# A change to a kernel

A Trainium2 kernel in Tile for eight cores. Each change is traced through the code before it is run; then its result is given, and at the end why.

## The inputs

From the reference program:

~~~python
D_MODEL = 1024
BATCH = 1
SEQ = 256
DEPTH = 2
D_MIX = 2 * D_MODEL
ATTN_HEAD_DIM = 128
N_ATTN_HEADS = D_MODEL // ATTN_HEAD_DIM
D_ATTN = N_ATTN_HEADS * ATTN_HEAD_DIM
MOBA_BLOCK = 256
MOBA_TOPK = 3
Q_BLOCK = 128
SSD_HEAD_DIM = 64
D_SSD = D_MIX - D_ATTN
N_SSD_HEADS = D_SSD // SSD_HEAD_DIM
SSD_GROUPS = 2
SSD_STATE = 128
SSD_CONV = 4
SSD_CHUNK = 256
D_CONV_CH = D_SSD + 2 * SSD_GROUPS * SSD_STATE
D_IN_PROJ = 4 * D_ATTN + D_SSD + D_CONV_CH + N_SSD_HEADS
SEQ_ALIGN = 256
EPS = 1e-6
kernel_name = "hymba_moba_ssd_hybrid"
_drawn_inputs = setup_float32
def setup_float32(seed: int = 0) -> dict:
    key = jax.random.key(0)
    ks = jax.random.split(key, 13)
    f32 = jnp.float32
    x = jax.random.normal(ks[0], (BATCH, SEQ, D_MODEL), f32)
    ln_w = 1.0 + 0.01 * jax.random.normal(ks[1], (DEPTH, D_MODEL), f32)
    w_in = jax.random.normal(ks[2], (DEPTH, D_MODEL, D_IN_PROJ), f32) * D_MODEL ** -0.5
    q_norm_w = 1.0 + 0.01 * jax.random.normal(ks[3], (DEPTH, ATTN_HEAD_DIM), f32)
    k_norm_w = 1.0 + 0.01 * jax.random.normal(ks[4], (DEPTH, ATTN_HEAD_DIM), f32)
    conv_w = jax.random.normal(ks[5], (DEPTH, SSD_CONV, D_CONV_CH), f32) * SSD_CONV ** -0.5
    conv_b = 0.01 * jax.random.normal(ks[6], (DEPTH, D_CONV_CH), f32)
    dt0 = jnp.exp(jax.random.uniform(ks[7], (DEPTH, N_SSD_HEADS), f32,
                                     minval=float(np.log(1e-3)), maxval=float(np.log(1e-1))))
    dt_bias = dt0 + jnp.log(-jnp.expm1(-dt0))
    a_log = jnp.log(jax.random.uniform(ks[8], (DEPTH, N_SSD_HEADS), f32, minval=1.0, maxval=16.0))
    d_skip = 1.0 + 0.01 * jax.random.normal(ks[9], (DEPTH, N_SSD_HEADS), f32)
    ssd_norm_w = 1.0 + 0.01 * jax.random.normal(ks[10], (DEPTH, D_SSD), f32)
    w_out = jax.random.normal(ks[11], (DEPTH, D_MIX, D_MODEL), f32) * D_MIX ** -0.5
    return {"x": x, "ln_w": ln_w, "w_in": w_in, "q_norm_w": q_norm_w, "k_norm_w": k_norm_w,
            "conv_w": conv_w, "conv_b": conv_b, "dt_bias": dt_bias, "a_log": a_log,
            "d_skip": d_skip, "ssd_norm_w": ssd_norm_w, "w_out": w_out}
def setup_float32(seed=0):
    import zlib
    import numpy as np
    out = dict(_drawn_inputs(seed))
    spreads = {}
    factors = {'ln_w': 4.343,
     'q_norm_w': 8.0,
     'k_norm_w': 8.0,
     'conv_b': 4.821,
     'd_skip': 8.0,
     'ssd_norm_w': 6.874}
    for name, (base, spread) in spreads.items():
        noise = np.random.default_rng([zlib.crc32(name.encode()), seed]).standard_normal(out[name].shape)
        drawn = base * np.exp(spread * noise) if base else spread * noise
        out[name] = __import__('jax').numpy.asarray(drawn.astype(out[name].dtype))
    for name, factor in factors.items():
        out[name] = (out[name] * factor).astype(out[name].dtype)
    return out
def setup_inputs():
    return {k: jnp.asarray(v).astype(jnp.bfloat16) for k, v in setup_float32(0).items()}
~~~

## The kernel

This version passes the check below. Parts that the changes do not touch are left out, as marked.

~~~python
import numpy as np
import ml_dtypes
import concourse.bass as bass
from concourse import mybir
import concourse.tile as tile
BF = mybir.dt.bfloat16
FP16 = mybir.dt.float16
F32 = mybir.dt.float32
AF = mybir.ActivationFunctionType
OP = mybir.AluOpType
AX = mybir.AxisListType
EPS = 1e-6
AXES = ("core_a", "core_b", "hbm")
LNEXP = "natural_log_exp_and_others"
SILU = "silu_and_others"
OV, ODT, OQ, OK, OB, OC, OX, OZ, OG, WC = 0, 128, 130, 258, 386, 514, 642, 770, 898, 1026
def input_shard_spec():
    return {
        "w_out": (None, None, AXES),
        "dt_bias": (None, AXES),
        "a_log": (None, AXES),
        "d_skip": (None, AXES),
        }
def _consts():
    p = np.arange(128)[:, None]
    f = np.arange(128)[None, :]
    m = np.arange(256)[None, :]
    dist = np.where(m <= 128 + p, -(128.0 + p - m), -1e30)
    tri = (p <= f).astype(np.float32)
    ones = np.ones((128, 128), np.float32)
    return np.concatenate([dist, tri, ones, tri], axis=1).astype(ml_dtypes.bfloat16)
def _slopes():
    i = np.eye(128, dtype=np.float32)
    return np.stack([i * 2.0 ** -(c + 1) for c in range(8)]).astype(ml_dtypes.bfloat16)
def _gmean():
    t = np.zeros((128, 2, 128), np.float32)
    t[0:4, 0] = 1.0 / 512
    t[4:8, 1] = 1.0 / 512
    return t.astype(ml_dtypes.bfloat16)
def kernel(tc, ins, outs):
    nc = tc.nc
    PE, DVE, ACT, POOL, SP = nc.tensor, nc.vector, nc.scalar, nc.gpsimd, nc.sync
    ET = mybir.EngineType
    w_in = ins["w_in"]
    cst_d = nc.inline_tensor(_consts(), name="cst_tab")
    sl_d = nc.inline_tensor(_slopes(), name="sl_tab")
    gm_d = nc.inline_tensor(_gmean(), name="gm_tab")
    with tc.sbuf_pool(name="sb", bufs=1) as sb, tc.psum_pool(name="ps", bufs=7) as pp, \
            tc.psum_pool(name="pd", bufs=1) as pd, \
            tc.manual_schedule(engines={ET.Activation, ET.PE, ET.DVE, ET.Pool}):
        def T(shape, dt, name):
            return sb.tile(shape, dt, name=name)
        def PS(name):
            return pp.tile([128, 512], F32, name=name, tag="ps")
        small = pd.tile([128, 512], F32, name="small")
        X = T([128, 2, 1024], BF, "X")
        idt = T([128, 128], BF, "idt")
        cst = T([128, 640], BF, "cst")
        sid = T([128, 128], BF, "sid")
        gmT = T([128, 2, 128], BF, "gmT")
        PR0 = T([8, 128], BF, "PR0")
        PR = T([30, 128], BF, "PR")
        PR2 = T([21, 128], BF, "PR2")
        sv = T([128, 3, 4], BF, "sv")
        W = [T([128, 8, WC], BF, f"W{l}") for l in range(2)]
        Wo = [T([128, 16, 128], BF, f"Wo{l}") for l in range(2)]
        Xown = T([128, 2, 128], BF, "Xown")
        xr = ins["x"][0].rearrange("(t p) d -> p t d", p=128)
        wi = [w_in[l].rearrange("(k p) c -> p k c", p=128) for l in range(2)]
        wor = [ins["w_out"][l].rearrange("(k p) c -> p k c", p=128) for l in range(2)]
        cw = ins["conv_w"].rearrange("l t c -> (l t) c")
        SP.dma_start(out=X[:, 0, :], in_=xr[:, 0, :])
        ACT.dma_start(out=X[:, 1, :], in_=xr[:, 1, :])
        ACT.preload_act_table_set(LNEXP)
        one_t = T([128, 128], BF, "one_t")
        DVE.memset(one_t[:], 1.0)
        POOL.affine_select(idt[:], one_t[:], [[-1, 128]], OP.is_equal, 0.0, base=0, channel_multiplier=1)
        pid = SP.partition_id()
        grp = pid // 4
        gpid = POOL.partition_id()
        ggrp = gpid // 4
        ACT.dma_start(out=PR0[:], in_=ins["ln_w"][0].rearrange("(k p) -> k p", p=128))
        for i, k in enumerate(("dt_bias", "a_log")):
            ACT.dma_start(out=sv[:, i, :], in_=ins[k].rearrange("l h -> (l h)").unsqueeze(0).to_broadcast([128, 4]))
        POOL.dma_start(out=PR[0:8, :], in_=cw[:, 1024:1280][:, bass.ds(ggrp * 128, 128)])
        POOL.dma_start(out=PR[8:16, :], in_=cw[:, 1280:1536][:, bass.ds(ggrp * 128, 128)])
        POOL.dma_start(out=PR[16:24, :], in_=cw[:, bass.ds(gpid * 128, 128)])
        POOL.dma_start(out=PR[24:26, :], in_=ins["conv_b"][:, 1024:1280][:, bass.ds(ggrp * 128, 128)])
        POOL.dma_start(out=PR[26:28, :], in_=ins["conv_b"][:, 1280:1536][:, bass.ds(ggrp * 128, 128)])
        POOL.dma_start(out=PR[28:30, :], in_=ins["conv_b"][:, bass.ds(gpid * 128, 128)])
        POOL.dma_start(out=PR2[0:1, :], in_=ins["ln_w"][1:2, bass.ds(gpid * 128, 128)])
        POOL.dma_start(out=sid[:], in_=sl_d[bass.ds(gpid, 1), :, :].rearrange("o p f -> (o p) f"))
        def load_cols(l, off, col):
            return SP.dma_start(out=W[l][:, :, off:off + 128], in_=wi[l][:, :, col:col + 1024][:, :, bass.ds(pid * 128, 128)])
        def load_bc(l, off, col):
            return SP.dma_start(out=W[l][:, :, off:off + 128], in_=wi[l][:, :, col:col + 256][:, :, bass.ds(grp * 128, 128)])
        def load_dt(l):
            return SP.dma_start(out=W[l][:, :, ODT:ODT + 2], in_=wi[l][:, :, 6656:6672][:, :, bass.ds(pid * 2, 2)])
        load_cols(0, OQ, 0)
        load_dt(0)
        load_cols(0, OK, 1024)
        load_cols(0, OV, 2048)
        SP.dma_start(out=PR2[1:3, :], in_=ins["q_norm_w"][:, :])
        SP.dma_start(out=PR2[3:5, :], in_=ins["k_norm_w"][:, :])
        SP.dma_start(out=PR2[5:21, :], in_=ins["ssd_norm_w"].rearrange("l (k p) -> (l k) p", p=128))
        SP.dma_start(out=cst[:], in_=cst_d[:, :])
        load_bc(0, OB, 6144)
        load_bc(0, OC, 6400)
        SP.dma_start(out=sv[:, 2, :], in_=ins["d_skip"].rearrange("l h -> (l h)").unsqueeze(0).to_broadcast([128, 4]))
        SP.dma_start(out=gmT[:], in_=gm_d[:, :, :])
        load_cols(0, OX, 5120)
        load_cols(0, OZ, 4096)
        load_cols(0, OG, 3072)
        SP.dma_start(out=Wo[0][:, 8:16, :], in_=wor[0][:, 8:16, :])
        SP.dma_start(out=Xown[:], in_=xr[:, :, bass.ds(pid * 128, 128)])
        SP.dma_start(out=Wo[0][:, 0:8, :], in_=wor[0][:, 0:8, :])
        load_cols(1, OQ, 0)
        load_cols(1, OK, 1024)
        load_dt(1)
        ident = idt[:]
        dist = cst[:, 0:256]
        tri1 = cst[:, 256:512]
        mask3 = cst[:, 256:640]
        ones_h = T([128, 512], FP16, "ones_h")
        DVE.memset(ones_h[:], 1.0)
        ones_f = T([128, 1], F32, "ones_f")
# ... lines 127 to 133 left out
        DVE.memset(eps_c[:, 1:2], EPS * EPS)
        e1, e2 = eps_c[:, 0:1], eps_c[:, 1:2]
        def warm(n):
            for _ in range(n):
                PE.matmul(small[:, 0:384], ones_h[:, 0:128], ones_h[:, 0:384], start=True, stop=True)
        up = [T([128, 3, 260], FP16, f"up{l}") for l in range(2)]
        for l in range(2):
            DVE.memset(up[l][:, :, 0:4], 0.0)
        def rsqrt(out, src, bias, scratch, scale=1.0):
            ACT.activation(scratch, src, AF.Ln, bias=bias, scale=scale)
            ACT.activation(out, scratch, AF.Exp, scale=-0.5)
        par = T([128, 51], F32, "par")
# ... lines 146 to 154 left out
        xl0 = T([128, 8, 256], FP16, "xl0")
# ... lines 156 to 175 left out
        def xsrc(k):
            return xps[k // 2][:, (k % 2) * 256:(k % 2) * 256 + 256]
# ... lines 178 to 181 left out
        KORD = (6, 0, 7, 1, 4, 2, 5, 3)
        def xlo(eng, k):
            eng.scalar_tensor_tensor(xl0[:, k, :], xsrc(k), lnw0[:, k:k + 1], xh0[:, k, :], OP.mult, OP.subtract)
        qws = T([128, 2], F32, "qws")
        svf = T([128, 3, 4], F32, "svf")
# ... lines 187 to 189 left out
        ident_f = T([128, 128], F32, "ident_f")
        ident_h = T([128, 128], FP16, "ident_h")
        dgw = [T([128, 12, 128], BF, f"dgw{l}") for l in range(2)]
        dgD = [T([128, 128], BF, f"dgD{l}") for l in range(2)]
        def conv_diag(eng, l, b):
            for t in range(4):
                col = b * 8 + l * 4 + t
                eng.tensor_scalar(dgw[l][:, b * 4 + t, :], ident, par[:, col:col + 1], 1.0, OP.mult, OP.mult)
        def wo_scale(eng, l, ks):
            for k in ks:
                eng.tensor_scalar(Wos[l][:, k, :], Wo[l][:, 8 + k, :], par[:, 35 + 8 * l + k:36 + 8 * l + k], 1.0, OP.mult, OP.mult)
        def skip_diag(l):
            for h in range(2):
                q = slice(h * 64, (h + 1) * 64)
                POOL.tensor_scalar(dgD[l][q, :], idt[q, :], svf[q, 2, l * 2 + h:l * 2 + h + 1], 1.0, OP.mult, OP.mult)
        gY = [T([128, 8, 256], BF, f"gY{l}") for l in range(2)]
        gA = [[T([128, 8, 128], FP16, f"gA{l}{t}") for t in range(2)] for l in range(2)]
        gX = T([128, 8, 256], FP16, "gX")
        gO = [T([128, 8, 128], BF, f"gO{t}") for t in range(2)]
        shared = [t[:] for t in gY + gA[0] + gA[1] + [gX] + gO] + [t[0:8, :] for t in [gS] + gQ]
        class Layer:
            def __init__(s, l, cc, xh):
                s.l, s.cc, s.xh, s.N, s.La, s.dec = l, cc, xh, f"_{l}", {}, {}
                N = s.N
                s.qk = s.vps = s.nps = s.sps = s.xb01 = s.xb2 = None
                s.tile = lambda shape, dt, name: T(shape, dt, name + N)
            def ps(s, attr):
                if getattr(s, attr, None) is None:
                    setattr(s, attr, PS(attr + s.N))
                return getattr(s, attr)
            def proj(s, dst, off, src=None, start=True, stop=True, part=(0, 8)):
                src = s.xh if src is None else src
                for i, k in list(enumerate(KORD))[part[0]:part[1]]:
                    PE.matmul(dst, W[s.l][:, k, off:off + 128], src[:, k, :], start=(start and i == 0),
                              stop=(stop and i == 7), skip_group_check=True)
            def p_v(s, part=(0, 8)):
                v = s.ps("vps")
                for i, k in list(enumerate(KORD))[part[0]:part[1]]:
                    for t in range(2):
                        PE.matmul(v[:, t * 256:t * 256 + 130], s.xh[:, k, t * 128:(t + 1) * 128], W[s.l][:, k, OV:OV + 130],
                                  start=(i == 0 and t == 0), stop=(i == 7), skip_group_check=True)
            def qkp(s, j):
                return s.ps(f"qk{j}")[:, 0:256]
            def p_qk(s, j):
                s.proj(s.qkp(j), (OQ, OK)[j], stop=(s.l == 1))
            def p_q_half(s, t):
                o = slice(t * 128, (t + 1) * 128)
                for i, k in enumerate(KORD):
                    PE.matmul(s.qkp(0)[:, o], W[s.l][:, k, OQ:OQ + 128], s.xh[:, k, o], start=(i == 0 and t == 0),
                              stop=(i == 7), skip_group_check=True)
            def p_lo(s, j):
                s.proj(s.qkp(j), (OQ, OK)[j], xl0, start=False)
            def rstat(s):
                rps = s.ps("rps")
                PE.matmul(rps[:, 0:256], o1k[:, :], gS[:], start=True, stop=True)
                s.r_b = s.tile([128, 256], F32, "r_b")
                s.rc = s.tile([128, 2], F32, "rc")
                rsqrt(s.r_b[:], rps[:, 0:256], e1, s.tile([128, 256], F32, "lr")[:])
                rj = s.tile([128, 2, 128], F32, "rj")
                for t in range(2):
                    DVE.scalar_tensor_tensor(rj[:, t, :], s.r_b[:, t * 128:(t + 1) * 128], 1.0, ident, OP.mult, OP.mult,
                                             accum_out=s.rc[:, t:t + 1])
            def sq(s, j):
                if j == 0:
                    s.sqt = s.tile([128, 512], FP16, "sq")
                    s.rq = s.tile([128, 512], F32, "rq")
                    s.lq = s.tile([128, 512], F32, "lq")
                ACT.activation(s.sqt[:, j * 256:j * 256 + 256], s.qkp(j), AF.Square, scale=float(128 ** -0.5))
            def nmm(s, j):
                n = s.ps(f"nps{j}")[:, 0:256]
                if s.l == 1:
                    PE.matmul(n, epsm[:], gS[:], start=True, stop=False)
                PE.matmul(n, ones_h[:, 0:128], s.sqt[:, j * 256:j * 256 + 256], start=(s.l == 0), stop=True)
            def nln(s, j):
                ACT.activation(s.lq[:, j * 256:j * 256 + 256], s.ps(f"nps{j}")[:, 0:256], AF.Ln, bias=e2 if s.l == 1 else e1)
            def nexp(s, j):
                ACT.activation(s.rq[:, j * 256:j * 256 + 256], s.lq[:, j * 256:j * 256 + 256], AF.Exp, scale=-0.5)
            def nstat(s, j):
                s.nmm(j)
                s.nln(j)
                s.nexp(j)
            def soft1(s):
                l = s.l
                s.u = u = s.tile([128, 2, 2], F32, "u")
                if l == 0:
                    DVE.tensor_tensor(u[:], s.vps[:].rearrange("p (t c) -> p t c", t=2)[:, :, 128:130],
                                      svf[:, 0, 0:2].unsqueeze(1).to_broadcast([128, 2, 2]), OP.add)
                else:
                    for t in range(2):
                        DVE.scalar_tensor_tensor(u[:, t, :], s.vps[:, t * 256 + 128:t * 256 + 130], s.rc[:, t:t + 1],
                                                 svf[:, 0, 2 * l:2 * l + 2], OP.mult, OP.add)
                s.au = au = s.tile([128, 4], F32, "au")
                uf = u[:].rearrange("p t h -> p (t h)")
                DVE.scalar_tensor_tensor(au[:], uf, -1.0, uf, OP.mult, OP.min)
                ACT.activation(au[:], au[:], AF.Exp)
                ACT.activation(au[:], au[:], AF.Ln, bias=ones_f[:, 0:1])
            def soft2(s):
                l, u, au = s.l, s.u, s.au
                s.dt = s.tile([128, 2, 2], F32, "dt")
                uf = u[:].rearrange("p t h -> p (t h)")
                DVE.scalar_tensor_tensor(s.dt[:].rearrange("p t h -> p (t h)"), uf, 0.0, au[:], OP.max, OP.add)
                s.dA = s.tile([128, 2, 2], F32, "dA")
                DVE.scalar_tensor_tensor(s.dA[:], s.dt[:], -1.0, aneg[:, 2 * l:2 * l + 2].unsqueeze(1).to_broadcast([128, 2, 2]),
                                         OP.mult, OP.mult)
            def la(s, h, eng):
                La = s.tile([128, 3, 128], BF, f"La{h}")
                for i, (m, t) in enumerate(((strict[:], 0), (tri1[:, 128:256], 1), (strict[:], 1))):
                    eng.tensor_scalar(La[:, i, :], m, s.dA[:, t, h:h + 1], 1.0, OP.mult, OP.mult)
                s.La[h] = La
            def vcopy(s):
                s.v = s.tile([128, 2, 128], FP16, "v")
                if s.l == 0:
                    ACT.activation(s.v[:], s.vps[:].rearrange("p (t c) -> p t c", t=2)[:, :, 0:128], AF.Copy)
                else:
                    for t in range(2):
                        DVE.tensor_scalar(s.v[:, t, :], s.vps[:, t * 256:t * 256 + 128], s.rc[:, t:t + 1], None, OP.mult)
            def qkn(s, j):
                l = s.l
                t = s.tile([128, 256], F32 if l == 0 else FP16, "qn" if j == 0 else "kn")
                DVE.scalar_tensor_tensor(t[:], s.qkp(j), qws[:, l:l + 1] if j == 0 else par[:, 33 + l:34 + l], s.rq[:, j * 256:j * 256 + 256],
                                         OP.mult, OP.mult)
                if j == 0:
                    s.qn = t
                else:
                    s.kn = t
            def scores(s):
                sp = s.ps("sps")
                PE.matmul(sp[:, 0:256], sid[:], dist, start=True, stop=False, skip_group_check=True)
                PE.matmul(sp[:, 256:384], sid[:], dist[:, 128:256], start=False, stop=False, skip_group_check=True)
                PE.matmul(sp[:, 0:256], s.qn[:, 128:256], s.kn[:], start=False, stop=True, skip_group_check=True)
                PE.matmul(sp[:, 256:384], s.qn[:, 0:128], s.kn[:, 0:128], start=False, stop=True, skip_group_check=True)
            def smax(s):
                s.nm = s.tile([128, 2], F32, "nm")
                s.sm = s.tile([128, 2], F32, "sm")
                s.P = s.tile([128, 384], FP16, "P")
                DVE.tensor_reduce(s.nm[:, 1:2], s.sps[:, 0:256], AX.X, OP.max, negate=True)
                DVE.tensor_reduce(s.nm[:, 0:1], s.sps[:, 256:384], AX.X, OP.max, negate=True)
            def sexp(s):
                ACT.activation(s.P[:, 0:256], s.sps[:, 0:256], AF.Exp, bias=s.nm[:, 1:2], accum_out=s.sm[:, 1:2])
                ACT.activation(s.P[:, 256:384], s.sps[:, 256:384], AF.Exp, bias=s.nm[:, 0:1], accum_out=s.sm[:, 0:1])
            def sdiag(s):
                ri = s.tile([128, 2], F32, "ri")
                DVE.reciprocal(ri[:], s.sm[:])
                s.dg = s.tile([128, 2, 128], FP16, "dg")
                for t in (1, 0):
                    DVE.tensor_scalar(s.dg[:, t, :], ident, ri[:, t:t + 1], 1.0, OP.mult, OP.mult)
            def ptr(s):
                tp = s.ps("tps")
                PE.matmul(tp[:, 128:256], s.P[:, 0:128], s.dg[:, 1, :], start=True, stop=True)
                PE.matmul(tp[:, 256:384], s.P[:, 128:256], s.dg[:, 1, :], start=True, stop=True)
                PE.matmul(tp[:, 0:128], s.P[:, 256:384], s.dg[:, 0, :], start=True, stop=True)
            def ptcopy(s):
                s.PT = s.tile([128, 384], FP16, "PT")
                ACT.activation(s.PT[:], s.tps[:, 0:384], AF.Copy)
            def pv(s):
                o = s.ps("ops")
                PE.matmul(o[:, 0:256], s.v[:, 0, :], s.PT[:, 0:256], start=True, stop=False)
                PE.matmul(o[:, 128:256], s.v[:, 1, :], s.PT[:, 256:384], start=False, stop=True)
            def xbp(s, b):
                return s.ps(f"xb{b}")[:, 0:256]
            def cvp(s, b):
                return s.ps(f"cv{b}")[:, 0:256]
            def p_x(s, b, part=(0, 8)):
                s.proj(s.xbp(b), (OB, OC, OX)[b], part=part)
            def upc(s, b, eng):
                o = up[s.l][:, b, 4:260]
                if s.l == 1:
                    DVE.tensor_tensor(o, s.xbp(b), s.r_b[:], OP.mult)
                elif eng is ACT:
                    ACT.activation(o, s.xbp(b), AF.Copy)
                else:
                    DVE.tensor_copy(o, s.xbp(b))
            def conv(s, b):
                o = s.cvp(b)
                for t in range(4):
                    PE.matmul(o, dgw[s.l][:, b * 4 + t, :], up[s.l][:, b, 1 + t:257 + t], start=(t == 0), stop=(t == 3))
            def csilu(s, b):
                if b == 0:
                    s.xbc = s.tile([128, 3, 256], FP16, "xbc")
                c = 24 + 2 * b + s.l
                ACT.activation(s.xbc[:, b, :], s.cvp(b), AF.Silu, bias=par[:, c:c + 1])
            def decay(s, h):
                gp = s.ps(f"gp{h}")
                La = s.La[h]
                PE.matmul(gp[:, 0:256], La[:, 0, :], tri1, start=True, stop=False, skip_group_check=True)
                PE.matmul(gp[:, 128:256], La[:, 1, :], tri1[:, 0:128], start=False, stop=False, skip_group_check=True)
                PE.matmul(gp[:, 256:384], La[:, 2, :], tri1[:, 0:128], start=False, stop=True, skip_group_check=True)
            def dexp(s, h):
                s.dec[h] = s.tile([128, 384], BF, f"dec{h}")
                ACT.activation(s.dec[h][:], getattr(s, f"gp{h}")[:, 0:384], AF.Exp)
            def cb(s):
                c = s.ps("cbp")
                BT, CT = s.xbc[:, 0, :], s.xbc[:, 1, :]
                PE.matmul(c[:, 0:256], BT[:, 0:128], CT[:, 0:256], start=True, stop=True)
                PE.matmul(c[:, 256:384], BT[:, 128:256], CT[:, 128:256], start=True, stop=True)
            def gt(s):
                s.GT = s.tile([128, 384], BF, "GT")
                DVE.tensor_tensor(s.GT[:], s.cbp[:, 0:384], mask3, OP.mult)
            def mt(s):
                s.MT = [s.tile([128, 384], BF, f"MT{h}") for h in range(2)]
                for h in range(2):
                    DVE.tensor_tensor(s.MT[h][:], s.GT[:], s.dec[h][:], OP.mult)
            def xt(s):
                x = s.ps("xtp")
                for t in range(2):
                    PE.matmul(x[:, t * 128:(t + 1) * 128], s.xbc[:, 2, t * 128:(t + 1) * 128], ident, start=True, stop=True)
            def xdtm(s):
                s.xdt = s.tile([128, 2, 2, 64], BF, "xdt")
                for t in range(2):
                    for h in range(2):
                        o = t * 128 + h * 64
                        ACT.activation(s.xdt[:, t, h, :], s.xtp[:, o:o + 64], AF.Copy, scale=s.dt[:, t, h:h + 1])
            def y(s):
                yp = s.ps("yps")
                PE.matmul(yp[:, 0:256], dgD[s.l][:], s.xbc[:, 2, :], start=True, stop=False, skip_group_check=True)
                for h in range(2):
                    o = slice(h * 64, (h + 1) * 64)
                    PE.matmul(yp[o, 0:256], s.xdt[:, 0, h, :], s.MT[h][:, 0:256], start=False, stop=False, skip_group_check=True)
                    PE.matmul(yp[o, 128:256], s.xdt[:, 1, h, :], s.MT[h][:, 256:384], start=False, stop=True, skip_group_check=True)
            def gzp(s, j):
                return s.ps(f"gz{j}")[:, 0:256]
            def p_g(s, j, part=(0, 8)):
                s.proj(s.gzp(j), (OG, OZ)[j], part=part)
            def gscale(s, j):
                if not hasattr(s, "ghh"):
                    s.ghh = s.tile([128, 2, 256], FP16, "gh")
                DVE.tensor_tensor(s.ghh[:, j, :], s.gzp(j), s.r_b[:], OP.mult)
            def gate(s, j):
                if not hasattr(s, "gs"):
                    s.gs = s.tile([128, 2, 256], FP16, "gs")
                src = s.gzp(j)
                if s.l == 1:
                    src = s.ghh[:, j, :]
                ACT.activation(s.gs[:, j, :], src, AF.Silu)
            def send_y(s, t, step=2):
                l, cc = s.l, s.cc
                o = slice(t * 128, (t + 1) * 128)
                if step != 1:
                    if t == 0:
                        s.yz = s.tile([128, 256], BF, "yz")
                    DVE.tensor_tensor(s.yz[:, o], s.yps[:, o], s.gs[:, 1, o], OP.mult)
                if step != 0:
                    sem = cc.sems[5 * l + t]
                    cc.remote_dma_broadcast_einops(gY[l][:, :, o], s.yz[:, o], remote_sem=sem, repeat="R p f -> S p R f")
                    cc.wait_inc(sem, 16, acquire=[gY[l][:, :, o]])
            def ysq(s):
                s.ysqt = s.tile([128, 256], BF, "ysq")
                DVE.tensor_tensor(s.ysqt[:], s.yz[:], s.yz[:], OP.mult)
                PE.matmul(s.ps("ysp")[0:1, 0:256], ones_b[:], s.ysqt[:], start=True, stop=True)
            def send_q(s):
                l, cc = s.l, s.cc
                yss = s.tile([1, 256], BF, "yss")
                s.yss = DVE.tensor_copy(yss[:], s.ysp[0:1, 0:256])
                cc.remote_dma_broadcast_einops(gQ[l][0:8, :], yss[:], remote_sem=cc.sems[5 * l + 2], repeat="R p f -> S (R p) f")
                cc.wait_inc(cc.sems[5 * l + 2], 16, acquire=[gQ[l][0:8, :]])
            def send_a(s):
                l, cc = s.l, s.cc
                at = s.tile([128, 2, 128], FP16, "at")
                for t in range(2):
                    o = slice(t * 128, (t + 1) * 128)
                    s.ati = DVE.tensor_tensor(at[:, t, :], s.ops[:, o], s.gs[:, 0, o], OP.mult)
                    cc.remote_dma_broadcast_einops(gA[l][t][:], at[:, t, :], remote_sem=cc.sems[5 * l + 3 + t], repeat="R p f -> S p R f")
                for t in range(2):
                    cc.wait_inc(cc.sems[5 * l + 3 + t], 16, acquire=[gA[l][t][:]])
        with tc.collective(replica_groups=[list(range(8))], shared_outs=shared, sems=15) as cc:
            L0 = Layer(0, cc, xh0)
            L0.p_qk(0)
            L0.p_qk(1)
            L0.p_v()
            for k in KORD:
                xlo(DVE, k)
            PE.matmul(small[:, 400:430], PR[:], idt[0:30, 0:30], start=True, stop=True)
            DVE.tensor_copy(svf[:, 0:2, :], sv[:, 0:2, :])
            ACT.activation(aneg[:], svf[:, 1, :], AF.Exp)
            L0.soft1()
            DVE.tensor_copy(par[:, 0:30], small[:, 400:430])
            conv_diag(POOL, 0, 0)
            L0.vcopy()
            DVE.tensor_scalar(strict[:], tri1[:, 0:128], -1.0, 1.0, OP.mult, OP.add)
            L0.soft2()
            L0.p_lo(0)
            L0.sq(0)
            L0.p_lo(1)
            L0.sq(1)
            L0.la(0, POOL)
            L0.la(1, DVE)
            L0.nmm(0)
            PE.matmul(small[:, 432:453], PR2[:], idt[0:21, 0:21], start=True, stop=True)
            L0.p_x(0, (0, 4))
            L0.nmm(1)
            L0.p_x(0, (4, 8))
            L0.nln(0)
            L0.nexp(0)
            L0.nln(1)
            L0.nexp(1)
            DVE.tensor_copy(par[:, 30:51], small[:, 432:453])
            DVE.tensor_scalar(qws[:], par[:, 31:33], float(128 ** -0.5), None, OP.mult)
            conv_diag(DVE, 0, 1)
            L0.qkn(0)
            L0.qkn(1)
            L0.upc(0, DVE)
            L0.decay(1)
            L0.decay(0)
            L0.p_x(1, (0, 4))
            L0.dexp(1)
            L0.dexp(0)
            L0.scores()
            L0.p_x(1, (4, 8))
            L0.smax()
            L0.sexp()
            ACT.preload_act_table_set(SILU)
            conv_diag(POOL, 0, 2)
            DVE.tensor_copy(svf[:, 2, :], sv[:, 2, :])
            skip_diag(0)
            L0.upc(1, DVE)
            L0.conv(0)
            L0.p_x(2)
            L0.conv(1)
            L0.sdiag()
            L0.upc(2, DVE)
            L0.csilu(0)
            L0.csilu(1)
            wo_scale(POOL, 0, range(8))
            L0.p_g(1, (0, 4))
            L0.conv(2)
            L0.ptr()
            L0.cb()
            L0.csilu(2)
            L0.gt()
            L0.ptcopy()
            L0.p_g(1, (4, 6))
            L0.xt()
            L0.p_g(1, (6, 8))
            L0.xdtm()
            L0.mt()
            L0.gate(1)
            L0.pv()
            L0.y()
            L0.p_g(0)
            for t in range(2):
                L0.send_y(t)
# ... lines 531 to 540 left out
            def hold(inst, after):
                tc.add_manual_dep(inst.ins, after.ins.name, mybir.DependencyInfo(mybir.DependencyClass.Sync, mybir.DependencyReason.DATA))
            hold(load_cols(1, OV, 2048), L0.ati)
            opA, opG = [PS("opA0"), PS("opA1")], [PS("opG0"), PS("opG1")]
            for t in range(2):
                PE.matmul(opA[t][:, 0:128], Xown[:, t, :], ident, start=True, stop=False)
            rgp = [PS("rgp0"), PS("rgp1")]
            rg = T([128, 2, 256], F32, "rg")
# ... lines 549 to 552 left out
            def grouped(t):
                for g in range(2):
                    for k in range(4):
                        PE.matmul(opG[t][:, g * 128:(g + 1) * 128], Wos[0][:, 4 * g + k, :], gY[0][:, 4 * g + k, t * 128:(t + 1) * 128],
                                  start=(k == 0), stop=(k == 3))
            def group_rms(t):
                for g in range(2):
                    PE.matmul(rgp[t][:, g * 128:(g + 1) * 128], gmT[:, g, :], gQ[0][:, t * 128:(t + 1) * 128], start=True, stop=True)
                rsqrt(rg[:, t, :], rgp[t][:, 0:256], e1, lg[:, t, :])
# ... lines 562 to 571 left out
            for t in range(2):
                o = slice(t * 128, (t + 1) * 128)
                for k in range(8):
                    PE.matmul(opA[t][:, 0:128], Wo[0][:, k, :], gA[0][t][:, k, :], start=False, stop=False)
                for g in range(2):
                    PE.matmul(opA[t][:, 0:128], ident_h[:], tg[:, t, g * 128:(g + 1) * 128], start=False, stop=(g == 1))
                ACT.activation(xs1[:, t, :], opA[t][:, 0:128], AF.Copy, scale=lw1)
                cc.remote_dma_broadcast_einops(gX[:, :, o], xs1[:, t, :], remote_sem=cc.sems[10 + t], repeat="R p f -> S p R f")
            for t in range(2):
                cc.wait_inc(cc.sems[10 + t], 16, acquire=[gX[:, :, t * 128:(t + 1) * 128]])
            for t in range(2):
                o = slice(t * 128, (t + 1) * 128)
# ... lines 584 to 586 left out
            s1i = DVE.tensor_copy(s1[:], s1p[0:1, 0:256])
            cc.remote_dma_broadcast_einops(gS[0:8, :], s1[:], remote_sem=cc.sems[12], repeat="R p f -> S (R p) f")
            cc.wait_inc(cc.sems[12], 16, acquire=[gS[0:8, :]])
            for ld in ((load_bc, OB, 6144), (load_bc, OC, 6400), (load_cols, OX, 5120), (load_cols, OZ, 4096), (load_cols, OG, 3072)):
                hold(ld[0](1, ld[1], ld[2]), s1i)
            hold(SP.dma_start(out=Wo[1][:], in_=wor[1]), s1i)
            for t in range(2):
                DVE.tensor_copy(x1[:, t * 128:(t + 1) * 128], opA[t][:, 0:128])
            for b in range(3):
                conv_diag(DVE, 1, b)
            skip_diag(1)
            warm(6)
            L1 = Layer(1, cc, gX)
            L1.p_q_half(0)
            L1.p_q_half(1)
            L1.sq(0)
            L1.rstat()
            L1.p_qk(1)
            L1.sq(1)
            L1.nmm(0)
            L1.p_v((0, 4))
            L1.nmm(1)
            L1.nln(0)
            L1.nexp(0)
            L1.nln(1)
            L1.nexp(1)
            L1.p_v((4, 8))
            L1.qkn(0)
            L1.soft1()
            L1.qkn(1)
            L1.soft2()
            L1.la(0, POOL)
            L1.la(1, DVE)
            L1.p_x(0)
            L1.p_x(1, (0, 4))
            L1.scores()
            L1.decay(1)
            L1.dexp(1)
            L1.p_x(1, (4, 8))
            L1.smax()
            L1.sexp()
            L1.decay(0)
            L1.dexp(0)
            ACT.preload_act_table_set(SILU)
            L1.upc(0, DVE)
            L1.upc(1, DVE)
            L1.p_x(2)
            L1.conv(0)
            L1.conv(1)
            L1.sdiag()
            L1.upc(2, DVE)
            L1.vcopy()
            L1.csilu(0)
            L1.csilu(1)
            wo_scale(POOL, 1, range(8))
            L1.conv(2)
            L1.ptr()
            L1.cb()
            L1.csilu(2)
            L1.gt()
            L1.ptcopy()
            L1.p_g(1, (0, 3))
            L1.xt()
            L1.p_g(1, (3, 8))
            L1.xdtm()
            L1.mt()
            L1.gscale(1)
            L1.gate(1)
            L1.pv()
            L1.y()
            L1.p_g(0)
            for t in range(2):
                L1.send_y(t)
# ... lines 660 to 667 left out
            for t in range(2):
                PE.matmul(fA[t][:, 0:128], x1[:, t * 128:(t + 1) * 128], ident_f[:], start=True, stop=False)
            warm(1)
            for t in range(2):
# ... lines 672 to 691 left out
            for t in range(2):
                cc.wait_inc(cc.sems[13 + t], 16, acquire=[gO[t][:]])
        for t in range(2):
            SP.dma_start(out=outs[0][0].rearrange("(t p) d -> p t d", p=128)[:, t, :], in_=gO[t][:].rearrange("p r f -> p (r f)"))
~~~

## The check

Each version is built for the chip and then run in the instruction-level simulator with its race detector on. The run must end, and the outputs must be finite and agree with the reference within bounds. A version can fail by a data race, a semaphore race, a deadlock, NaN or inf, wrong values, a read of memory that it has not written, or a refusal by the build. The simulator fills memory that was never written with NaN and refuses most reads of bytes that still belong to an earlier tile. Tile gives a tile its slot at its first write; tiles of one tag take their slots in the order in which the code first writes them, while other ready work may be reordered; a deadlock over slots is found when the kernel is built. The race detector takes semaphore waits and drains, with what follows from them, as order. Queue order serves between TensorE's matmuls and transposes, except in the row-tile case below; on another engine it does not order a compute instruction's write after an earlier compute instruction's read, whatever the distance. It also counts as data races, when nothing orders them, two engines on one PSUM bank and 32-partition quadrant, reads included; two matmuls from different row tiles of one tiling mode into one bank and quadrant; and two Pool instructions in which different Q7 cores both read or both write the same 16 partitions, the cores being counted from each operand's start partition. A wait on an engine's compute instruction covers its earlier compute instructions. Most reads of SBUF or PSUM bytes last written under another tensor's name are refused, padding included.

## Change 1, to the kernel above

~~~diff
--- before.py
+++ after.py
@@ -21,30 +21,15 @@
         "a_log": (None, AXES),
         "d_skip": (None, AXES),
         }
-def _consts():
-    p = np.arange(128)[:, None]
-    f = np.arange(128)[None, :]
-    m = np.arange(256)[None, :]
-    dist = np.where(m <= 128 + p, -(128.0 + p - m), -1e30)
-    tri = (p <= f).astype(np.float32)
-    ones = np.ones((128, 128), np.float32)
-    return np.concatenate([dist, tri, ones, tri], axis=1).astype(ml_dtypes.bfloat16)
 def _slopes():
     i = np.eye(128, dtype=np.float32)
     return np.stack([i * 2.0 ** -(c + 1) for c in range(8)]).astype(ml_dtypes.bfloat16)
-def _gmean():
-    t = np.zeros((128, 2, 128), np.float32)
-    t[0:4, 0] = 1.0 / 512
-    t[4:8, 1] = 1.0 / 512
-    return t.astype(ml_dtypes.bfloat16)
 def kernel(tc, ins, outs):
     nc = tc.nc
     PE, DVE, ACT, POOL, SP = nc.tensor, nc.vector, nc.scalar, nc.gpsimd, nc.sync
     ET = mybir.EngineType
     w_in = ins["w_in"]
-    cst_d = nc.inline_tensor(_consts(), name="cst_tab")
     sl_d = nc.inline_tensor(_slopes(), name="sl_tab")
-    gm_d = nc.inline_tensor(_gmean(), name="gm_tab")
     with tc.sbuf_pool(name="sb", bufs=1) as sb, tc.psum_pool(name="ps", bufs=7) as pp, \
             tc.psum_pool(name="pd", bufs=1) as pd, \
             tc.manual_schedule(engines={ET.Activation, ET.PE, ET.DVE, ET.Pool}):
@@ -56,6 +41,8 @@
         X = T([128, 2, 1024], BF, "X")
         idt = T([128, 128], BF, "idt")
         cst = T([128, 640], BF, "cst")
+        one512 = T([128, 128], BF, "one512")
+        dst = T([128, 256], BF, "dst")
         sid = T([128, 128], BF, "sid")
         gmT = T([128, 2, 128], BF, "gmT")
         PR0 = T([8, 128], BF, "PR0")
@@ -90,6 +77,16 @@
         POOL.dma_start(out=PR[28:30, :], in_=ins["conv_b"][:, bass.ds(gpid * 128, 128)])
         POOL.dma_start(out=PR2[0:1, :], in_=ins["ln_w"][1:2, bass.ds(gpid * 128, 128)])
         POOL.dma_start(out=sid[:], in_=sl_d[bass.ds(gpid, 1), :, :].rearrange("o p f -> (o p) f"))
+        POOL.memset(cst[:, 384:512], 1.0)
+        for o in (256, 512):
+            POOL.affine_select(cst[:, o:o + 128], cst[:, 384:512], [[1, 128]], OP.is_ge, 0.0, base=0, channel_multiplier=-1)
+        POOL.iota(dst[:], [[1, 256]], base=-128, channel_multiplier=-1, allow_small_or_imprecise_dtypes=True)
+        POOL.affine_select(cst[:, 0:256], dst[:], [[-1, 256]], OP.is_ge, -1e30, base=128, channel_multiplier=1)
+        POOL.memset(one512[:], 1.0 / 512)
+        POOL.affine_select(gmT[:, 0, :], one512[:], [[0, 128]], OP.is_ge, 0.0, base=3, channel_multiplier=-1)
+        POOL.affine_select(one512[:], one512[:], [[0, 128]], OP.is_ge, 0.0, base=7, channel_multiplier=-1)
+        POOL.affine_select(gmT[:, 1, :], one512[:], [[0, 128]], OP.is_ge, 0.0, base=-4, channel_multiplier=1)
+        POOL.tensor_copy(Xown[:], X[:, :, bass.ds(gpid * 128, 128)])
         def load_cols(l, off, col):
             return SP.dma_start(out=W[l][:, :, off:off + 128], in_=wi[l][:, :, col:col + 1024][:, :, bass.ds(pid * 128, 128)])
         def load_bc(l, off, col):
@@ -103,16 +100,13 @@
         SP.dma_start(out=PR2[1:3, :], in_=ins["q_norm_w"][:, :])
         SP.dma_start(out=PR2[3:5, :], in_=ins["k_norm_w"][:, :])
         SP.dma_start(out=PR2[5:21, :], in_=ins["ssd_norm_w"].rearrange("l (k p) -> (l k) p", p=128))
-        SP.dma_start(out=cst[:], in_=cst_d[:, :])
         load_bc(0, OB, 6144)
         load_bc(0, OC, 6400)
         SP.dma_start(out=sv[:, 2, :], in_=ins["d_skip"].rearrange("l h -> (l h)").unsqueeze(0).to_broadcast([128, 4]))
-        SP.dma_start(out=gmT[:], in_=gm_d[:, :, :])
         load_cols(0, OX, 5120)
         load_cols(0, OZ, 4096)
         load_cols(0, OG, 3072)
         SP.dma_start(out=Wo[0][:, 8:16, :], in_=wor[0][:, 8:16, :])
-        SP.dma_start(out=Xown[:], in_=xr[:, :, bass.ds(pid * 128, 128)])
         SP.dma_start(out=Wo[0][:, 0:8, :], in_=wor[0][:, 0:8, :])
         load_cols(1, OQ, 0)
         load_cols(1, OK, 1024)
@@ -232,19 +226,27 @@
                 return s.ps(f"qk{j}")[:, 0:256]
             def p_qk(s, j):
                 s.proj(s.qkp(j), (OQ, OK)[j], stop=(s.l == 1))
+            def p_k(s, part):
+                s.proj(s.qkp(1), OK, part=part)
             def p_q_half(s, t):
                 o = slice(t * 128, (t + 1) * 128)
                 for i, k in enumerate(KORD):
                     PE.matmul(s.qkp(0)[:, o], W[s.l][:, k, OQ:OQ + 128], s.xh[:, k, o], start=(i == 0 and t == 0),
                               stop=(i == 7), skip_group_check=True)
-            def p_lo(s, j):
-                s.proj(s.qkp(j), (OQ, OK)[j], xl0, start=False)
-            def rstat(s):
+            def p_lo_qk(s):
+                for i, k in enumerate(KORD):
+                    for j in range(2):
+                        PE.matmul(s.qkp(j), W[s.l][:, k, (OQ, OK)[j]:(OQ, OK)[j] + 128], xl0[:, k, :], start=False,
+                                  stop=(i == 7), skip_group_check=True)
+            def rstat1(s):
                 rps = s.ps("rps")
                 PE.matmul(rps[:, 0:256], o1k[:, :], gS[:], start=True, stop=True)
                 s.r_b = s.tile([128, 256], F32, "r_b")
                 s.rc = s.tile([128, 2], F32, "rc")
-                rsqrt(s.r_b[:], rps[:, 0:256], e1, s.tile([128, 256], F32, "lr")[:])
+                s.lr = s.tile([128, 256], F32, "lr")
+                ACT.activation(s.lr[:], rps[:, 0:256], AF.Ln, bias=e1)
+            def rstat2(s):
+                ACT.activation(s.r_b[:], s.lr[:], AF.Exp, scale=-0.5)
                 rj = s.tile([128, 2, 128], F32, "rj")
                 for t in range(2):
                     DVE.scalar_tensor_tensor(rj[:, t, :], s.r_b[:, t * 128:(t + 1) * 128], 1.0, ident, OP.mult, OP.mult,
@@ -363,11 +365,18 @@
                 o = s.cvp(b)
                 for t in range(4):
                     PE.matmul(o, dgw[s.l][:, b * 4 + t, :], up[s.l][:, b, 1 + t:257 + t], start=(t == 0), stop=(t == 3))
+            def convp(s, b):
+                c = s.tile([128, 256], FP16, f"cvs{b}")
+                u, p = up[s.l], b * 8 + s.l * 4
+                POOL.tensor_scalar(c[:], u[:, b, 4:260], par[:, p + 3:p + 4], 1.0, OP.mult, OP.mult)
+                for t in range(3):
+                    POOL.scalar_tensor_tensor(c[:], u[:, b, 1 + t:257 + t], par[:, p + t:p + t + 1], c[:], OP.mult, OP.add)
+                s.cvs = c
             def csilu(s, b):
                 if b == 0:
                     s.xbc = s.tile([128, 3, 256], FP16, "xbc")
                 c = 24 + 2 * b + s.l
-                ACT.activation(s.xbc[:, b, :], s.cvp(b), AF.Silu, bias=par[:, c:c + 1])
+                ACT.activation(s.xbc[:, b, :], s.cvs[:] if b == 0 else s.cvp(b), AF.Silu, bias=par[:, c:c + 1])
             def decay(s, h):
                 gp = s.ps(f"gp{h}")
                 La = s.La[h]
@@ -394,18 +403,18 @@
                 for t in range(2):
                     PE.matmul(x[:, t * 128:(t + 1) * 128], s.xbc[:, 2, t * 128:(t + 1) * 128], ident, start=True, stop=True)
             def xdtm(s):
-                s.xdt = s.tile([128, 2, 2, 64], BF, "xdt")
+                s.xdt = [s.tile([128, 2, 64], BF, f"xdt{t}") for t in range(2)]
                 for t in range(2):
                     for h in range(2):
                         o = t * 128 + h * 64
-                        ACT.activation(s.xdt[:, t, h, :], s.xtp[:, o:o + 64], AF.Copy, scale=s.dt[:, t, h:h + 1])
+                        ACT.activation(s.xdt[t][:, h, :], s.xtp[:, o:o + 64], AF.Copy, scale=s.dt[:, t, h:h + 1])
             def y(s):
                 yp = s.ps("yps")
                 PE.matmul(yp[:, 0:256], dgD[s.l][:], s.xbc[:, 2, :], start=True, stop=False, skip_group_check=True)
                 for h in range(2):
                     o = slice(h * 64, (h + 1) * 64)
-                    PE.matmul(yp[o, 0:256], s.xdt[:, 0, h, :], s.MT[h][:, 0:256], start=False, stop=False, skip_group_check=True)
-                    PE.matmul(yp[o, 128:256], s.xdt[:, 1, h, :], s.MT[h][:, 256:384], start=False, stop=True, skip_group_check=True)
+                    PE.matmul(yp[o, 0:256], s.xdt[0][:, h, :], s.MT[h][:, 0:256], start=False, stop=False, skip_group_check=True)
+                    PE.matmul(yp[o, 128:256], s.xdt[1][:, h, :], s.MT[h][:, 256:384], start=False, stop=True, skip_group_check=True)
             def gzp(s, j):
                 return s.ps(f"gz{j}")[:, 0:256]
             def p_g(s, j, part=(0, 8)):
@@ -455,76 +464,74 @@
             L0 = Layer(0, cc, xh0)
             L0.p_qk(0)
             L0.p_qk(1)
-            L0.p_v()
             for k in KORD:
                 xlo(DVE, k)
             PE.matmul(small[:, 400:430], PR[:], idt[0:30, 0:30], start=True, stop=True)
-            DVE.tensor_copy(svf[:, 0:2, :], sv[:, 0:2, :])
+            PE.matmul(small[:, 430:451], PR2[:], idt[0:21, 0:21], start=True, stop=True)
+            L0.p_lo_qk()
+            L0.sq(0)
+            L0.sq(1)
+            DVE.tensor_copy(par[:, 0:51], small[:, 400:451])
+            DVE.tensor_scalar(qws[:], par[:, 31:33], float(128 ** -0.5), None, OP.mult)
+            DVE.tensor_copy(svf[:], sv[:])
             ACT.activation(aneg[:], svf[:, 1, :], AF.Exp)
-            L0.soft1()
-            DVE.tensor_copy(par[:, 0:30], small[:, 400:430])
-            conv_diag(POOL, 0, 0)
-            L0.vcopy()
+            conv_diag(DVE, 0, 1)
+            conv_diag(POOL, 0, 2)
             DVE.tensor_scalar(strict[:], tri1[:, 0:128], -1.0, 1.0, OP.mult, OP.add)
-            L0.soft2()
-            L0.p_lo(0)
-            L0.sq(0)
-            L0.p_lo(1)
-            L0.sq(1)
-            L0.la(0, POOL)
-            L0.la(1, DVE)
+            L0.p_v((0, 2))
             L0.nmm(0)
-            PE.matmul(small[:, 432:453], PR2[:], idt[0:21, 0:21], start=True, stop=True)
-            L0.p_x(0, (0, 4))
+            L0.p_v((2, 4))
             L0.nmm(1)
-            L0.p_x(0, (4, 8))
+            L0.p_v((4, 8))
             L0.nln(0)
             L0.nexp(0)
             L0.nln(1)
             L0.nexp(1)
-            DVE.tensor_copy(par[:, 30:51], small[:, 432:453])
-            DVE.tensor_scalar(qws[:], par[:, 31:33], float(128 ** -0.5), None, OP.mult)
-            conv_diag(DVE, 0, 1)
             L0.qkn(0)
+            L0.soft1()
             L0.qkn(1)
+            L0.vcopy()
+            L0.p_x(0)
+            L0.soft2()
+            L0.la(0, POOL)
             L0.upc(0, DVE)
+            L0.la(1, DVE)
+            L0.scores()
+            L0.convp(0)
+            skip_diag(0)
+            L0.smax()
             L0.decay(1)
+            L0.dexp(1)
+            L0.p_x(1, (0, 2))
             L0.decay(0)
-            L0.p_x(1, (0, 4))
-            L0.dexp(1)
+            L0.sexp()
             L0.dexp(0)
-            L0.scores()
-            L0.p_x(1, (4, 8))
-            L0.smax()
-            L0.sexp()
             ACT.preload_act_table_set(SILU)
-            conv_diag(POOL, 0, 2)
-            DVE.tensor_copy(svf[:, 2, :], sv[:, 2, :])
-            skip_diag(0)
+            L0.p_x(1, (2, 8))
             L0.upc(1, DVE)
-            L0.conv(0)
+            L0.sdiag()
             L0.p_x(2)
+            L0.upc(2, DVE)
             L0.conv(1)
-            L0.sdiag()
-            L0.upc(2, DVE)
+            L0.p_g(1, (0, 1))
+            L0.conv(2)
             L0.csilu(0)
             L0.csilu(1)
             wo_scale(POOL, 0, range(8))
-            L0.p_g(1, (0, 4))
-            L0.conv(2)
             L0.ptr()
+            L0.p_g(1, (1, 3))
+            L0.csilu(2)
+            L0.ptcopy()
             L0.cb()
-            L0.csilu(2)
             L0.gt()
-            L0.ptcopy()
-            L0.p_g(1, (4, 6))
+            L0.p_g(1, (3, 5))
             L0.xt()
-            L0.p_g(1, (6, 8))
+            L0.p_g(1, (5, 8))
             L0.xdtm()
             L0.mt()
             L0.gate(1)
+            L0.y()
             L0.pv()
-            L0.y()
             L0.p_g(0)
             for t in range(2):
                 L0.send_y(t)
@@ -592,7 +599,7 @@
             hold(SP.dma_start(out=Wo[1][:], in_=wor[1]), s1i)
             for t in range(2):
                 DVE.tensor_copy(x1[:, t * 128:(t + 1) * 128], opA[t][:, 0:128])
-            for b in range(3):
+            for b in (1, 2):
                 conv_diag(DVE, 1, b)
             skip_diag(1)
             warm(6)
@@ -600,13 +607,15 @@
             L1.p_q_half(0)
             L1.p_q_half(1)
             L1.sq(0)
-            L1.rstat()
-            L1.p_qk(1)
+            L1.rstat1()
+            L1.p_k((0, 4))
+            L1.nmm(0)
+            L1.p_k((4, 8))
+            L1.nln(0)
+            L1.rstat2()
             L1.sq(1)
-            L1.nmm(0)
             L1.p_v((0, 4))
             L1.nmm(1)
-            L1.nln(0)
             L1.nexp(0)
             L1.nln(1)
             L1.nexp(1)
@@ -614,46 +623,47 @@
             L1.qkn(0)
             L1.soft1()
             L1.qkn(1)
+            L1.p_x(0, (0, 5))
+            L1.scores()
+            L1.p_x(0, (5, 8))
+            L1.smax()
             L1.soft2()
             L1.la(0, POOL)
             L1.la(1, DVE)
-            L1.p_x(0)
-            L1.p_x(1, (0, 4))
-            L1.scores()
+            L1.upc(0, DVE)
+            L1.convp(0)
+            L1.p_x(1)
+            L1.sexp()
             L1.decay(1)
             L1.dexp(1)
-            L1.p_x(1, (4, 8))
-            L1.smax()
-            L1.sexp()
             L1.decay(0)
             L1.dexp(0)
             ACT.preload_act_table_set(SILU)
-            L1.upc(0, DVE)
             L1.upc(1, DVE)
             L1.p_x(2)
-            L1.conv(0)
+            L1.sdiag()
             L1.conv(1)
-            L1.sdiag()
             L1.upc(2, DVE)
             L1.vcopy()
+            L1.conv(2)
             L1.csilu(0)
             L1.csilu(1)
             wo_scale(POOL, 1, range(8))
-            L1.conv(2)
+            L1.p_g(1, (0, 3))
             L1.ptr()
+            L1.csilu(2)
             L1.cb()
-            L1.csilu(2)
             L1.gt()
             L1.ptcopy()
-            L1.p_g(1, (0, 3))
+            L1.p_g(1, (3, 4))
             L1.xt()
-            L1.p_g(1, (3, 8))
+            L1.p_g(1, (4, 8))
             L1.xdtm()
             L1.mt()
             L1.gscale(1)
             L1.gate(1)
+            L1.y()
             L1.pv()
-            L1.y()
             L1.p_g(0)
             for t in range(2):
                 L1.send_y(t)
~~~

### Trace

1. Hunks in order.
   - The `_consts`/`_gmean` tables and their two inline tensors go; SBUF tiles `one512` (256 B) and `dst` (512 B) come.
   - Pool builds `cst`, `gmT` and `Xown`; three SP loads go.
   - `p_k` and `p_lo_qk` replace parts of `p_qk` and `p_lo`; `rstat` splits in two.
   - `convp` does block 0's convolution on Pool; `csilu` reads `s.cvs` for b=0.
   - `xdt` becomes two tiles.
   - Both layer schedules are reordered. `small[:, 430:451]` replaces 432:453, with one `par` copy. L1 diagonals are built for b in (1, 2).

2. Does `cst` hold the same table? The old columns were dist 0:256, tri 256:384, ones 384:512, tri 512:640. `POOL.memset(cst[:, 384:512], 1.0)` gives the ones. The selects at o=256 and o=512 keep 1.0 where f − p ≥ 0, which is p ≤ f, the old tri. The source columns are disjoint from both destinations.

3. Distances: `iota` gives −128 + m − p. At p=0, m=0 that is −128; at p=127, m=0 it is −255; at p=0, m=255 it is 127. All are integers below 256 in magnitude, exact in bf16. The select keeps 128 + p − m ≥ 0, the old `m <= 128 + p`, and fills −1e30. The Trainium skill's GPSIMD page gives iota to that engine. The output is bf16, with a flag that names small dtypes.

4. `gmT`: plane 0 keeps 3 − p ≥ 0, rows 0..3. `one512` is then cut in place to rows 0..7, and plane 1 keeps p − 4 ≥ 0, rows 4..7. Values are 1/512, exact. Does the in-place cut disturb plane 0? Plane 0's read comes first in code and Tile records the write-after-read. Every operand starts at partition 0, so the same Q7 core owns the same 16 partitions throughout, and no pair of these instructions crosses cores.

5. `Xown`: `X[:, :, bass.ds(gpid * 128, 128)]` has shape [128, 2, 128], as `Xown` has. For gpid=7 the slice is 896:1024, in bounds. `gpid` is a Pool register and the reader is a Pool instruction. X's writers are the two opening DMAs under that name; Tile makes Pool wait for them. Both memories are SBUF, so Pool's lack of PSUM does not matter. A register-held start on a compute operand is the less ordinary piece; it only moves along the row, not across partitions, and 128 bf16 steps keep alignment.

6. `small`: 400:430 takes PR's 30 columns and 430:451 takes PR2's 21, so `par[:, 0:51]` from `small[:, 400:451]` maps 1:1. The second `start=True` clears has_written bits for the bank, not data, as the skill's PSUM page says; nothing accumulates there. PR2's row 0 still lands in column 30, and q_norm in 31:33 for `qws`. Each is read after this copy in code. Whether an unseen line uses 430:432 cannot be shown.

7. `p_lo_qk`: i=0, k=6 adds to qk0, then qk1; i=7, k=3 sets stop on both. The two groups sit in separate banks, each opened by `p_qk` with one start. `sq(0)` and `sq(1)` follow, so they read full sums. `p_k((0, 4))` starts at i=0, and (4, 8) ends at i=7 without a new start. `nmm(0)` between them writes another bank.

8. `convp`: is the tap order kept? `conv` pairs weight column b*8+l*4+t with `up[..., 1 + t:257 + t]`. `convp` gives column p+3 to 4:260, which is t=3, then t=0,1,2 with 1:257, 2:258, 3:259. For l=1, b=0, p=4, columns 4..7. It matches. Columns 0:4 of `up` are zeroed by the DVE memset and 4:260 filled by `upc(0, DVE)`, which precedes `convp` in both layers. `c` is written whole by the first `tensor_scalar`. Later steps read and write the same `c` elements in place, on the same cores. Rounding to fp16 after each tap costs about 2^-11 relative, below bf16's step.

9. Is the new operation legal for Pool? `POOL.scalar_tensor_tensor` takes SBUF fp16 tensors and an F32 [128, 1] scalar; no PSUM. The skill does not list that instruction for GPSIMD, nor exclude it. It calls elementwise work there slow, not impossible. This stays a modest refusal risk.

10. Removed `conv(0)`: is `dgw[:, 0:4]` read unwritten? No call to `conv(0)` remains in either printed schedule, and the loops for b=1,2 write planes 4..11. In `csilu`, the conditional evaluates `s.cvp(b)` only for b≠0, so no empty PSUM tile is made. `s.cvs` is set by `convp(0)` before `csilu(0)` in both.

11. Pool neighbours: `skip_diag(0)` works on partitions 0:64 and 64:128, where counting cores from the start partition matters. In the h=1 half, idt rows 64:79 meet core 0, while full-width readers use core 4. Its new predecessor `convp` reads `up`, `par` and `c`, none of which skip_diag reads. The full-width reader of `ident` is `conv_diag(POOL, 0, 2)`, now with `la` and `convp` between. These waits lie before it: `la(0, POOL)` on DVE's `dA`, `convp` on DVE's `upc`. Do those order the old idt read? They do not themselves cover Pool's read. However, `convp`'s chain reads back `c` after each write on the same engine, and Tile must put completion waits there; a wait on an engine's compute instruction covers its earlier compute instructions. That closes it before skip_diag starts.

12. PSUM slots, seven. L0: xps (from the index k // 2, four tiles), qk0, qk1 make six; `xlo` frees four. Then vps, nps0, nps1 give five. nln, qkn, soft1 and vcopy all precede `p_x(0)`, so xb0 starts almost alone. Next sps, gp1, xb1, gp0 with freed xb0: four. Later gz1, cv1, cv2, tps, cbp, xtp: readers run between, at most four or so live. L1: vps lives until the late `vcopy`, beside sps, xb1, gp1, gp0, xb2. No write waits on a reader later in code, so no slot cycle shows.

13. Queue cycles: Pool in L0 runs conv_diag, la(0), convp, skip_diag, wo_scale before `send_y`; the waits of these on other engines point to DVE work or loads earlier in code. `strict` waits on Pool's tri. `svf[:]` now waits on `d_skip`'s SP load, which waits on no compute instruction. L1's held loads still hang on `L0.ati` and `s1i`, issued before L1.

14. `rstat1`/`rstat2`: `s.lr` is written by Ln before Exp. Outside `rstat2`, `rc` is first read by `soft1`, `r_b` by `upc`; both follow `rstat2`. Ln and Exp precede the SILU preload in both layers, `sexp` and `dexp` too. `aneg` and `dt` are written before `dA` and `la`.

15. `xdt[t]` is [128, 2, 64]; `[:, h, :]` is written by the four Copy activations and read by `y`, with h and t as before. Names `xdt0_0` to `xdt1_1` are distinct. `y` before `pv` swaps two independent banks.

16. Weighing: no fault was found. The remaining doubts are builder acceptance of Pool `scalar_tensor_tensor` and of the register-sliced `X`, and unseen lines. The riskiest new access is `convp`'s read of `up` and `par`, closed by `upc(0, DVE)` and the single `par` copy ahead of it. The forecast is that the version passes.

Verdict before the run: it passes the check (chance of passing: 75 in 100).

### Result

The version was refused by the build.

~~~text
ValueError: I-406: Engine Pool is invalid for TensorScalarPtr instruction. Must be DVE. A scalar_tensor_tensor runs only on the Vector engine (DVE), and the compiler refuses the program. Use nc.vector.scalar_tensor_tensor
~~~

## Trying a fix

The build message refuses a TensorScalarPtr instruction on engine Pool; a `scalar_tensor_tensor` runs only on DVE. The one printed line that issues it there is in the tap loop of `convp`: `POOL.scalar_tensor_tensor(c[:], ...)`, added by change 1 and called for both layers as `convp(0)`. Step 9 left the instruction as a modest refusal risk. `xlo` and every other printed call run on DVE, so no second place needs mending. A repair has to supply c = u * w + c with instructions Pool takes, so that block 0 stays off TensorE and DVE. The multiply can be the `tensor_scalar` form that `convp` already uses for tap 3, and the addition a `tensor_tensor`, which the Trainium skill's GPSIMD page describes on that engine. Moving the line to `DVE` would undo the aim of `convp`.

~~~diff
--- before.py
+++ after.py
@@ -371,5 +371,7 @@
                 POOL.tensor_scalar(c[:], u[:, b, 4:260], par[:, p + 3:p + 4], 1.0, OP.mult, OP.mult)
                 for t in range(3):
-                    POOL.scalar_tensor_tensor(c[:], u[:, b, 1 + t:257 + t], par[:, p + t:p + t + 1], c[:], OP.mult, OP.add)
+                    m = s.tile([128, 256], FP16, f"cvm{b}{t}")
+                    POOL.tensor_scalar(m[:], u[:, b, 1 + t:257 + t], par[:, p + t:p + t + 1], 1.0, OP.mult, OP.mult)
+                    POOL.tensor_tensor(c[:], c[:], m[:], OP.add)
                 s.cvs = c
             def csilu(s, b):
~~~

Both new instructions have forms that Pool takes, so the refusal should go. Each product has its own tile, six of 512 bytes per partition over both layers, and all operands start at partition 0, so the Q7 cores keep their partitions. Each addition waits for its product, which keeps the chain before `skip_diag(0)`. One more fp16 rounding per tap is small. The refusal may have hidden another fault, such as the register-sliced copy of `X` or a Pool core race. Chance of passing: 77 in 100.

The patched version passed the check.

The run confirms that the build takes `POOL.tensor_scalar` and `POOL.tensor_tensor` in `convp`, and that the outputs agree with the reference within bounds; the patched version was not run on a chip. The patch cures the fault for the check and gives up no part of the change, at the price of six more instructions and six tiles. The run tests the change as a whole, so no single hunk is proven alone.

## Why change 1 failed

The rule that decides the case is the compiler's, stated by the build: a `scalar_tensor_tensor` runs only on the Vector engine, whatever its operands, shapes or order. Before the change nothing tested it. Block 0's convolution ran on TensorE as `conv(0)`, and every printed `scalar_tensor_tensor` was issued on DVE, `xlo` included, since it is called as `xlo(DVE, k)`.

On a chip. The build refuses this version, so no program exists and nothing reaches a chip.

The trace in hindsight. Step 9 went wrong. It asked the right question about `POOL.scalar_tensor_tensor`, then closed it with "nor exclude it" and "a modest refusal risk". That took the absence of a rule as permission and checked only memory, dtype and the missing PSUM operand.

The code held a warning: the passing kernel issues every printed `scalar_tensor_tensor` on DVE, while Pool gets `tensor_scalar` in `skip_diag`, `la` and `conv_diag`. The new line in the tap loop is the first printed one that issues it on Pool. That was a hint, not proof; the rule itself belongs to the compiler.

Step 11 also leans on a loose argument. It lets `convp`'s chain of read-backs of `c` order the earlier read of `idt` before `skip_diag`, and no printed line shows the waits that it says Tile must put there. It also asks only which tensors the neighbours share, while the check counts partitions: `convp`'s last full-width instruction serves partitions 64 to 79 with core 4, the second half of `skip_diag(0)` serves them with core 0, and the step never says what orders that pair. The patched version keeps `skip_diag(0)` directly after `convp(0)` and passed, so no race was reported there. Step 8's tap arithmetic was right.

To carry over. When a change moves an operation to Pool that the kernel issues only on DVE, check that this instruction is allowed on Pool, not merely that its operands are in SBUF. For `scalar_tensor_tensor` the message says DVE only.
